# A change to a kernel

A Trainium2 kernel in Tile. Each change is traced through the code before it is run; then its result is given, and at the end why.

## The inputs

From the reference program:

~~~python
D_MODEL = 1024
BATCH = 1
SEQ = 256
DEPTH = 1
CTX_LEN = 256
GRID_W = 64
N_HEADS = 8
HEAD_DIM = 64
D_ATTN = N_HEADS * 2 * HEAD_DIM
D_HYENA = D_MODEL
SHORT_CONV = 3
FILTER_EMB = 33
FILTER_ORDER = 64
DECAY_TARGET = 1e-2
FAST_DECAY_PCT = 0.3
SLOW_DECAY_PCT = 1.5
D_FF = 2816
ROPE_THETA = 10000.0
Q_BLOCK = 128
N_MOD = 9
N_PROJ = 3 * D_HYENA + 3 * D_ATTN + 2 * D_MODEL
SPLITS = (3 * D_HYENA, 3 * D_HYENA + D_ATTN, 3 * D_HYENA + 2 * D_ATTN, 3 * D_HYENA + 3 * D_ATTN)
EPS = 1e-6
RWKV_HEAD = 64
RWKV_HEADS = 8
RWKV_DIM = RWKV_HEADS * RWKV_HEAD
W_LORA = 64
A_LORA = 64
G_LORA = 128
DECAY_SCALE = math.exp(-0.5)
LNX_EPS = 64e-5
ATT_HEADS = 8
ATT_KV_HEADS = 2
ATT_HEAD = 64
ATT_DIM = ATT_HEADS * ATT_HEAD
KV_DIM = ATT_KV_HEADS * ATT_HEAD
WINDOW = 128
BLOCK = 128
NEG_INF = -1e30
N_EXPERTS = 16
CAPACITY_FACTOR = 2
EXPERT_FF = 1024
NORM_EPS = 1e-6
RWKV_COLS = 3 * RWKV_DIM + G_LORA + 2 * W_LORA + 2 * A_LORA
_drawn_inputs = setup_inputs
def setup_inputs(seed=0):
    out = dict(first_inputs(seed))
    for name, value in second_inputs(seed + 1).items():
        if name != "x":
            out[name + "_2"] = value
    return out
def setup_inputs(seed=0):
    import zlib
    import numpy as np
    out = dict(_drawn_inputs(seed))
    spreads = {}
    factors = {'norm_g': 3.218,
     'hy_conv_b': 47.46,
     'filt_b1': 5.152,
     'filt_b2': 4.894,
     'filt_b3': 3.166,
     'filt_freq': 8.0,
     'lambda_q1': 5.025,
     'lambda_k1': 7.134,
     'subln_g': 92.349,
     'w_up_f_2': 3.54,
     'w_up_b_2': 3.886,
     'k_k_2': 200.0,
     'ln_x_b_2': 7.825,
     'attn_sink_2': 14.864,
     'a_up_f_2': 2.703,
     'a_up_b_2': 2.935,
     'k_a_2': 3.783,
     'ln_x_w_2': 2.955}
    for name, (base, spread) in spreads.items():
        noise = np.random.default_rng([zlib.crc32(name.encode()), seed]).standard_normal(out[name].shape)
        drawn = base * np.exp(spread * noise) if base else spread * noise
        out[name] = jnp.asarray(drawn.astype(out[name].dtype))
    for name, factor in factors.items():
        out[name] = (out[name] * factor).astype(out[name].dtype)
    return out
~~~

## The kernel

This version passes the check below. Parts that the changes do not touch are left out, as marked.

~~~python
import itertools
import math
from contextlib import ExitStack
import numpy as np
import concourse.bass as bass
import concourse.tile as tile
from concourse import mybir
F32 = mybir.dt.float32
F32R = mybir.dt.float32r
BF16 = mybir.dt.bfloat16
U32 = mybir.dt.uint32
I32 = mybir.dt.int32
# ... lines 13 to 16 left out
T = 256
D = 1024
KT = 8
# ... lines 20 to 24 left out
ROUND = 12582912.0
DECAY = math.exp(-0.5)
# ... lines 27 to 35 stand in the diff
    ("c", 8), ("c_ctx", 8), ("b_ada", 72), ("norm_g", 48), ("hy_conv_w", 72), ("hy_conv_b", 24),
    ("hy_bias", 8), ("subln_g", 1), ("norm_mix_g_2", 8), ("mu_prev_2", 15), ("mu_next_2", 15),
# ... lines 38 to 46 left out
class Net:
    def __init__(self, tc, A, out, tap=None):
        self.tc, self.nc, self.A, self.out = tc, tc.nc, A, out
# ... lines 50 to 60 left out
        self.junk = self.cst.tile([128, 1], F32, name="junk")
        self.eps = self.cst.tile([128, 1], F32, name="eps")
        nc.vector.memset(self.eps, EPS)
    def pool(self, name, bufs, space=None, side=None, es=None):
# ... lines 65 to 75 left out
        self.ps = self.pool(name, 1, space=PSUM, es=self.psx)
    def pt(self, tag, shape):
        return self.ps.tile(shape, F32, name=tag, tag=tag, bufs=self.banks[tag])
    def p(self, name, i=0, n=1):
        o = _PVO[name] + i
        return self.pv[:, o:o + n]
# ... lines 82 to 85 left out
    def aux(self, shape):
        return self.pt("aux" if "aux" in self.banks else "a0", shape)
    def weight_pool(self, n_raw, n_split):
        if hasattr(self, "wes"):
            self.wes.close()
        self.wes = ExitStack()
        self.n_raw, self.n_split = n_raw, n_split
        self.wp = self.pool(f"wp{n_raw}{n_split}", 1, side="left", es=self.wes)
    def weights(self, src, ring=False):
        nc = self.nc
        kt, cols = src.shape[1:]
        raw = self.raw_tile() if ring else self.wp.tile([128, kt, cols], F32, name="raw", tag="raw", bufs=self.n_raw)
# ... lines 98 to 113 left out
        for _ in self.gemm_steps(*args, **kw):
            pass
    def gemm_steps(self, src, x, n, consume, c0=0, c1=None, steps=1, ring=False):
        i = 0
        for c in range(c0, src.shape[0] if c1 is None else c1):
            hi, lo = self.weights(src[c], ring)
            kt, w = src.shape[2:]
            for m in range(w // 128):
                ps = self.mm([128, n])
                s = slice(m * 128, m * 128 + 128)
                for k in range(kt):
                    self.mm3(ps, (hi[:, k, s], lo[:, k, s]), (x[0][:, k, :], x[1][:, k, :]), k == 0, k == kt - 1)
                    if k < kt - 1 and (k + 1) % (kt // steps) == 0:
                        yield
                consume(i, ps)
                i += 1
                yield
    @staticmethod
    def run(steps):
        for _ in steps:
            pass
    @staticmethod
    def weave(main, side, per=1):
        for _ in main:
            for _ in range(per):
# ... lines 139 to 145 stand in the diff
    def rstd(self, parts):
        nc = self.nc
        r = self.wk.tile([128, 1], F32, name="rstd", tag="rstd", bufs=6)
# ... lines 149 to 151 left out
        nc.scalar.activation(out=r, in_=parts, func=AF.Sqrt, scale=1.0 / D, bias=self.eps)
        nc.vector.reciprocal(out=r, in_=r)
        return r
    def stats(self, n=1):
        return [self.wk.tile([128, 4], F32, name="stat", tag="stat", bufs=8) for _ in range(n)]
# ... lines 157 to 160 left out
    def row(self, a, pool, tag):
# ... lines 162 to 164 left out
            out.append(pool.tile([128, 512], F32, name="row", tag=tag, bufs=2))
# ... lines 166 to 172 left out
        for tt, d in enumerate(diag):
            self.nc.tensor.matmul(out=ps[:, tt * 128:tt * 128 + 128], lhsT=s[tt][:, k * 128:k * 128 + 128], rhs=d, start=True, stop=True)
    def ada_start(self):
        nc = self.nc
        self.sc = self.wk.tile([128, 8, 2], F32, name="sc")
        for v, nm in enumerate(("c", "c_ctx")):
            nc.scalar.activation(out=self.sc[:, :, v], in_=self.p(nm, 0, 8), func=AF.Silu)
        self.mods = self.wk.tile([128, 72, 2], F32, name="mods")
        self.nlam = self.wk.tile([128, 1], F32, name="nlam")
    def ada_raw(self, chunk, q, half, pool, bufs):
        raw = pool.tile([128, 4, 256], F32, name="araw", tag="araw", bufs=bufs)
        self.nc.sync.dma_start(out=raw, in_=self.A["w_ada"][chunk * 4 + q, :, half * 4:half * 4 + 4, :])
        return raw
    def ada_pe(self, chunk, q, pool):
        nc = self.nc
        ps = self.at([2, 256])
        for half in range(2):
            raw = self.ada_raw(chunk, q, half, pool, 10)
            for k in range(4):
                nc.tensor.matmul(out=ps, lhsT=self.sc[:, half * 4 + k, :], rhs=raw[:, k, :], start=(half + k == 0),
                                 stop=(half * 4 + k == 7))
        row = pool.tile([2, 256], F32, name="arow", tag="arow", bufs=2)
        nc.vector.tensor_copy(out=row, in_=ps)
        pc = self.mm([128, 2, 2])
        for m in range(2):
            nc.tensor.matmul(out=pc[:, m, :], lhsT=row[:, m * 128:m * 128 + 128], rhs=self.ident[0:2, 0:2], start=True, stop=True)
# ... lines 199 to 205 stand in the diff
            for v, acc in enumerate(accs):
                ps = self.aux([128, 2])
                for m in range(2):
                    nc.tensor.matmul(out=ps[:, m:m + 1], lhsT=acc[:, m * 128:m * 128 + 128], rhs=self.ones[:, 0:1],
                                     start=True, stop=True)
                o = chunk * 8 + q * 2
                nc.vector.tensor_tensor(out=self.mods[:, o:o + 2, v], in0=ps, in1=self.p("b_ada", o, 2), op=ALU.add)
# ... lines 213 to 219 stand in the diff
                        if half + k == 0:
                            nc.vector.tensor_scalar(out=acc, in0=raw[:, k, :], scalar1=c, scalar2=None, op0=ALU.mult)
                        else:
                            nc.vector.scalar_tensor_tensor(out=acc, in0=raw[:, k, :], scalar=c, in1=acc, op0=ALU.mult, op1=ALU.add)
                if half and late:
                    finish(*late.pop())
                yield
# ... lines 227 to 232 stand in the diff
                                            in1=self.p("norm_g", g * 8, 8), op0=ALU.add, op1=ALU.mult)
        return a
    def post_row(self, pool, tag, v, g, gate, factor):
        a = self.wk.tile([128, 8], F32, name="coef", tag="coef", bufs=2)
# ... lines 237 to 249 stand in the diff
    def prenorm(self, s, v, g, shift, scale, squares, h):
        nc = self.nc
        a = self.pre_coef(v, g, scale)
        diag = [self.diagonal(self.rstd(squares[tt][:, 0:2])) for tt in range(2)]
        yield
        for k in range(KT):
            ps = self.at([128, T])
            self.turned(ps, s, k, diag)
            t = self.wk.tile([128, T], F32, name="nt", tag="nt", bufs=3)
            b = self.mods[:, shift * 8 + k, v:v + 1]
# ... lines 260 to 265 left out
    def ffn_hidden(self, l, h, y, n, pl, side=iter(())):
        nc = self.nc
        w_in = self.A[f"w_ff_in{l}"]
        done = 0
        for part, nt in enumerate(FF_PARTS):
            hid = [pl.tile([128, nt, n], F32R, name=f"hid{i}", tag=f"hid{i}") for i in "hl"]
            for j in range(0, nt, 2):
# ... lines 273 to 275 left out
                for i, w in enumerate((wg, wu)):
                    for m in range(2):
                        ps = self.pt(("mm", "at")[i], [128, n])
                        c_ = slice(m * 128, m * 128 + 128)
                        for k in range(KT):
                            self.mm3(ps, (w[0][:, k, c_], w[1][:, k, c_]), (h[0][:, k, :], h[1][:, k, :]), k == 0, k == KT - 1)
                        if i == 0:
                            a.append(pl.tile([128, n], F32, name="act", tag="act", bufs=2))
                            nc.scalar.activation(out=a[m], in_=ps, func=AF.Silu)
# ... lines 285 to 291 stand in the diff
            for c in range(2):
                w = self.weights(self.A[f"w_ff_out{l}{part}"][c])
                for tt in range(n // 128):
                    ps = self.out_tile(hid, w, tt)
                    o = y[:, tt, c * 512:c * 512 + 512]
                    if part == 0:
# ... lines 298 to 304 stand in the diff
        t = slice(tt * 128, tt * 128 + 128)
# ... lines 306 to 320 stand in the diff
        self.wk_es = ExitStack()
        self.wk = self.pool("wk", 1, side="left", es=self.wk_es)
        self.sx = self.cst.tile([128, 2, D], F32, name="sx")
        self.xs = [self.sx[:, tt, :] for tt in range(2)]
        self.weight_pool(3, 2)
        self.filt_es = ExitStack()
        pf = self.pool("filt", 1, side="left", es=self.filt_es)
        self.h_es = ExitStack()
        hp = self.pool("h", 1, side="right", es=self.h_es)
        pair = lambda: [hp.tile([128, KT, 2 * T], F32R, name=f"h{q}", tag=f"h{q}") for q in "hl"]
        self.pair = pair
        cut = [slice(0, T), slice(T, 2 * T)]
        part = lambda x, i: [q[:, :, cut[i]] for q in x]
        self.u = pf.tile([128, KT, T], F32, name="u")
        self.x1 = [pf.tile([128, T], F32, name=f"x1{m}") for m in range(2)]
        es = ExitStack()
        pl = self.pool("ffn0", 1, es=es, side="right")
        yt = pl.tile([128, 4, D], F32, name="y")
        y = yt.rearrange("p a d -> p (a d)").rearrange("p (k t) -> p k t", k=KT)
# ... lines 340 to 345 stand in the diff
            for i, q in enumerate((1, 0)):
                self.ada_pe(q, 0, tmp)
                nc.sync.dma_start(out=(self.sx, ctx)[i], in_=self.A["xc"][i])
            for i in range(2):
                sums = self.stats(2)
                for tt in range(2):
                    for n in range(2):
                        self.square_sum(x[2 * i + tt][:, n * 512:n * 512 + 512], sums[tt][:, n:n + 1], n + tt == 0)
                diag += [self.diagonal(self.rstd(st[:, 0:2]), tmp) for st in sums]
            h = pair()
            for q in range(4):
                for k in (2 * q, 2 * q + 1):
                    ps = self.mm([128, 2 * T])
                    self.turned(ps, x, k, diag)
                    if k % 2:
# ... lines 361 to 369 stand in the diff
                                               op0=ALU.add, op1=ALU.mult)
                for j in range(2):
                    k = 2 * q + j
                    for i in range(2):
                        t = self.wk.tile([128, T], F32, name="nt", tag="nt", bufs=3)
                        nc.scalar.activation(out=t, in_=y[:, k, cut[i]], func=AF.Identity, scale=a[:, j, i:i + 1],
# ... lines 376 to 384 stand in the diff
        ctx = []
        for tt in range(2):
            ctx.append(pl.tile([128, D], F32, name="ctx", tag="araw", bufs=2))
            nc.sync.dma_start(out=ctx[tt], in_=self.A["xc"][1, :, tt])
# ... lines 389 to 405 stand in the diff
    def filters(self, pl, pf, h3):
# ... lines 407 to 413 stand in the diff
            yield from self.hyena_filter(pl, h3, n, dft)
    def dft_table(self, pl, i, eng=None):
        raw = pl.tile([128, 2, T], F32, name="dftr", tag="dec", bufs=1)
        self.nc.scalar.dma_start(out=raw, in_=self.A["dft"][:, i])
        t = [pl.tile([128, 2, T], F32R, name=f"dft{i}{q}") for q in "hl"]
        self.split(raw, t[0], t[1], eng)
        return t
    def filter_mlp(self, pl, h3):
        nc = self.nc
        tmp = lambda nm: pl.tile([128, 256], F32, name=nm, tag=nm, bufs=1)
        f = pl.tile([128, 2, 256], F32, name="w4", tag="w4").rearrange("p a b -> p (a b)")[0:64, 0:208]
        nc.scalar.dma_start(out=f, in_=self.A["fpk"])
        z = tmp("habs0")[0:33]
        nc.scalar.dma_start(out=z, in_=self.A["zT"])
        a, n = tmp("habs1")[0:64], tmp("delta")[0:64]
        h = z
        for i in range(3):
            ps = self.aux([64, T])
            k = h.shape[0]
            nc.tensor.matmul(out=ps, lhsT=f[0:k, i * 64:i * 64 + 64], rhs=h, start=True, stop=True)
            nc.vector.tensor_scalar(out=a, in0=ps, scalar1=f[:, 192 + i:193 + i], scalar2=f[:, 195:196],
                                    op0=ALU.add, op1=ALU.mult)
            nc.vector.tensor_scalar(out=n, in0=a, scalar1=1.0 / (2.0 * math.pi), scalar2=ROUND, op0=ALU.mult, op1=ALU.add)
            nc.vector.tensor_scalar(out=n, in0=n, scalar1=ROUND, scalar2=None, op0=ALU.subtract)
            nc.vector.scalar_tensor_tensor(out=a, in0=n, scalar=-TWO_PI_HI, in1=a, op0=ALU.mult, op1=ALU.add)
            nc.vector.scalar_tensor_tensor(out=a, in0=n, scalar=-TWO_PI_LO, in1=a, op0=ALU.mult, op1=ALU.add)
            nc.vector.tensor_scalar(out=a, in0=a, scalar1=3.1415925, scalar2=-3.1415925, op0=ALU.min, op1=ALU.max)
            h = tmp("dec")[0:64] if i < 2 else h3
            nc.scalar.activation(out=h, in_=a, func=AF.Sin)
            yield
        pr = tmp("delta")[0:64, 0:2]
        for i in range(2):
            nc.vector.tensor_tensor(out=pr[:, i:i + 1], in0=f[:, 196 + 2 * i:197 + 2 * i], in1=f[:, 197 + 2 * i:198 + 2 * i],
                                    op=ALU.mult)
        ps = self.aux([128, 2])
        nc.tensor.matmul(out=ps, lhsT=self.ones[0:64, :], rhs=pr, start=True, stop=True)
        e = tmp("habs1")[:, 0:2]
        nc.scalar.activation(out=e, in_=ps, func=AF.Exp)
        nc.vector.tensor_tensor(out=self.nlam, in0=e[:, 1:2], in1=e[:, 0:1], op=ALU.subtract)
        nc.vector.tensor_scalar(out=self.nlam, in0=self.nlam, scalar1=-0.2, scalar2=None, op0=ALU.add)
        yield
    def hyena_filter(self, pl, h3, n, dft):
# ... lines 456 to 458 left out
        part = lambda nm: [pl.tile([128, 2, 256], F32R, name=f"{nm}{i}", tag=f"{nm}{i}") for i in "hl"]
        tmp = lambda nm: pl.tile([128, 256], F32, name=nm, tag=nm, bufs=1)
# ... lines 461 to 465 left out
        ab = []
# ... lines 467 to 485 left out
        K, rn = self.hy[n // 2]
# ... lines 487 to 505 left out
    def hyena_conv(self, pl, n, dft, u, ypre):
        nc = self.nc
        C, S, CT, ST = dft
        K, rn = self.hy[n]
        part = lambda nm: [pl.tile([128, 2, 512], F32R, name=f"{nm}{i}", tag=f"{nm}{i}") for i in "hl"]
        ut = part("ut")
        for tt in range(2):
# ... lines 513 to 534 left out
        for j in range(4):
# ... lines 536 to 541 left out
            ch = n * 4 + j
# ... lines 543 to 546 left out
    def short_conv(self, ps, ch, out):
        nc = self.nc
        w = lambda j: self.p("hy_conv_w", j * 24 + ch)
        nc.scalar.activation(out=out, in_=ps, func=AF.Identity, scale=w(1), bias=self.p("hy_conv_b", ch))
        nc.vector.scalar_tensor_tensor(out=out[:, 1:T], in0=ps[:, 0:T - 1], scalar=w(0), in1=out[:, 1:T], op0=ALU.mult, op1=ALU.add)
        nc.vector.scalar_tensor_tensor(out=out[:, 0:T - 1], in0=ps[:, 1:T], scalar=w(2), in1=out[:, 0:T - 1], op0=ALU.mult, op1=ALU.add)
    def rope(self, pl, ps, tab, hi, lo):
# ... lines 554 to 561 left out
    def mixer_z(self, g):
        hx = [x[:, :, 0:T] for x in self.h]
        def keep(m, ps):
            self.short_conv(ps, 8 + 2 * g + m, self.x1[m])
        def mul(m, ps):
            t = self.u[:, 2 * g + m, :]
            self.short_conv(ps, 16 + 2 * g + m, t)
            self.nc.vector.tensor_tensor(out=t, in0=t, in1=self.x1[m], op=ALU.mult)
        yield from self.gemm_steps(self.A["w_in"], hx, T, keep, 4 + g, 5 + g)
        yield from self.gemm_steps(self.A["w_in"], hx, T, mul, 8 + g, 9 + g)
    def mixer(self):
# ... lines 573 to 575 left out
        hx = [x[:, :, 0:T] for x in h]
        with ExitStack() as es:
            pl = self.pool("mix", 1, es=es, side="right")
            yh = [pl.tile([128, KT, T], F32R, name=f"yh{i}", tag=f"yh{i}") for i in "hl"]
            with ExitStack() as es2:
                pc = self.pool("hyena", 1, es=es2, side="right")
                u = self.u
                x0 = pc.tile([128, KT, T], F32, name="x0")
                dft = []
                for i in range(4):
# ... lines 586 to 594 stand in the diff
                for m in range(KT):
# ... lines 596 to 607 stand in the diff
            def kvq(g, kk, qq, v):
                hi, lo = self.weights(w[16 + g])
                for m in range(2):
                    ps = self.mm([128, 2 * T])
                    s = slice(m * 128, m * 128 + 128)
# ... lines 613 to 616 left out
                    t = [pa.tile([128, 2 * T], F32R, name=f"k{q}", tag=f"k{q}", bufs=3) for q in "hl"]
# ... lines 618 to 622 left out
                    t = [pa.tile([128, T], F32R, name=f"q{q}", tag=f"q{q}", bufs=3) for q in "hl"]
# ... lines 624 to 664 left out
            row = self.post_row(pl, "row", 0, 3, 5, 1.0)
            sums = self.stats(2)
            for c in range(4):
                hi, lo = self.weights(self.A["w_o"][c])
                o = slice(c * 256, c * 256 + 256)
                for tt in range(2):
                    ps = self.mm([128, 256])
                    t = slice(tt * 128, tt * 128 + 128)
                    for k in range(KT):
                        self.mm3(ps, (mix[0][:, k, t], mix[1][:, k, t]), (hi[:, k, :], lo[:, k, :]), k == 0, k == KT - 1)
# ... lines 675 to 680 stand in the diff
        self.weight_pool(4, 3)
        with ExitStack() as es:
            pl = self.pool("ffn1", 1, es=es, side="right")
            h = [pl.tile([128, KT, T], F32R, name=f"h{q}") for q in "hl"]
            self.run(self.prenorm(self.xs, 0, 4, 6, 7, self.squares, h))
            y = pl.tile([128, 2, D], F32, name="y")
# ... lines 687 to 695 stand in the diff
        psq = self.aux([128, 2, T])
        for m in range(2):
            q, k = qq[m], kk[m]
            pT = [pa.tile([128, 4, T], F32R, name=f"pT{i}", tag=f"pT{i}", bufs=2) for i in "hl"]
            for qt in range(2):
                st = pa.tile([128, 4], F32, name="st", tag="st", bufs=4)
                p = []
                for mp in range(2):
                    r = slice(64 * mp, 64 * mp + 64)
# ... lines 705 to 725 left out
            sq = self.wk.tile([128, T], F32, name="sq", tag="nt", bufs=3)
# ... lines 727 to 745 left out
        A = self.A
# ... lines 747 to 750 left out
        h = [ph.tile([128, KT, T], F32R, name=f"h2{q}") for q in "hl"]
# ... lines 752 to 803 left out
        self.raw = self.pool("moe_raw", 1, side="right", es=self.raw_es)
        self.count = itertools.count()
        pc = self.pool("route_const", 1, side="right", es=self.raw_es)
        for nm, shape in (("iota", [128, T + 4]), ("stack", [128, 320]), ("slotmask", [16, 128])):
# ... lines 808 to 816 left out
            mg = [pr.tile([128, KT, T], F32R, name=f"mg{q}") for q in "hl"]
# ... lines 818 to 863 left out
        for nm, shape in (("rc", [128, 6, 128]), ("r64", [128, 9, 64]), ("d8", [128, 8])):
# ... lines 865 to 881 left out
        A = self.A
# ... lines 883 to 910 left out
            sq = self.wk.tile([128, T], F32, name="sq", tag="nt", bufs=3)
# ... lines 912 to 914 left out
            t = self.wk.tile([128, T], F32, name="nt", tag="nt", bufs=3)
# ... lines 916 to 930 left out
    def lanes(self, pl, ur, q, kv, fill):
        nc = self.nc
        slots = []
        for i in range(4):
            L = {"i": i}
# ... lines 936 to 986 left out
        W, kr, Wv, t0, t1 = (L[x] for x in ("W", "kr", "Wv", "t0", "t1"))
        kb, rb = c4(kr[:, 0, :]), c4(kr[:, 1, :])
        bb, kh, ab, ak, hb, hk, bt, kt = (L[x] for x in ("bb", "kh", "ab", "ak", "hb", "hk", "bt", "kt"))
        wl, wm, f = L["sm"][:, 0:4], L["sm"][:, 4:8], L["sm"][:, 8:12]
        last = 63 if d == 0 else 0
        ps = PS([128, 2, T])
        for tt in range(2):
# ... lines 994 to 1036 left out
        ps = PS([128, 2, 4, 64])
# ... lines 1038 to 1068 left out
        ps = PS([128, 4, 64])
# ... lines 1070 to 1079 left out
    def mm_heads(self, ps, w, x, start=True, stop=True):
# ... lines 1081 to 1087 left out
        ab, N, NT, P = L["ab"], c4(L["W"][:, 0, :]), c4(L["W"][:, 1, :]), c4(L["Wv"])
        cp, nt, t = (L[x] for x in ("cp", "nt", "sub"))
# ... lines 1090 to 1100 left out
        ps = self.pt(f"a{L['i']}", [128, 4, 8, 8])
# ... lines 1102 to 1116 left out
        ps = self.pt(f"a{L['i']}", [64, 4, 128])
# ... lines 1118 to 1139 left out
        sq = L["t0"].rearrange("p (c t) -> p c t", c=4)
# ... lines 1141 to 1146 left out
        ps = PS([128, T])
# ... lines 1148 to 1159 left out
        ps = PS([128, T])
# ... lines 1161 to 1163 left out
        ps = PS([128, T])
# ... lines 1165 to 1176 left out
        ps = self.pt(f"a{L['i']}", [128, 2, 128])
        for tt in range(2):
# ... lines 1179 to 1214 left out
    def moe(self):
        nc = self.nc
        A = self.A
# ... lines 1218 to 1220 left out
        E, CAP = 16, 32
        col = pm.tile([128, 2, 8], F32, name="col")
        self.sp = self.pool("moe_split", 1, es=es, side="left")
        self.raw2 = self.pool("moe_raw2", 1, es=es, side="left")
# ... lines 1225 to 1232 stand in the diff
            nc.scalar.activation(out=self.junk, in_=ss[:, 1, 0:1], func=AF.Exp, scale=-1.0)
            nc.vector.reciprocal(out=ss[:, 0, :], in_=ss[:, 1, :])
# ... lines 1235 to 1244 left out
            last = nc.vector.tensor_tensor(out=aff, in0=aff, in1=st[:, 1, :].unsqueeze(2).broadcast_to([128, 2, E]), op=ALU.mult)
# ... lines 1246 to 1266 left out
            P = pr.tile([128, 2, 4, E, 8], F32R, name="P2", tag="P2")
            rows = {}
            def gather(p, rds):
                if p not in rows:
                    rows[p] = [self.pt(tag, [128, 4, E, 8]) for tag in (("mm", "mm"), ("a0", "a0"), ("a1", "a1"), ("a2", "a3"))[p]]
                for j in range(2):
                    for q in range(2):
                        for tt in range(2):
                            self.tc.keep_in_program_order(nc.tensor.matmul(
                                out=rows[p][j][:, rds], lhsT=h[p][:, q, tt, j * 128:j * 128 + 128], rhs=P[:, tt, rds], start=(q + tt == 0),
                                stop=(q + tt == 2)))
            for rd in range(4):
                s = slice(rd * 8, rd * 8 + 8)
                nc.vector.max(out=val[:, s], in_=at)
                nc.vector.max_index(out=iu[:, s], in_max=val[:, s], in_values=at)
                if rd < 3:
                    nc.vector.match_replace(out=at, in_to_replace=val[:, s], in_values=at, imm_value=-1.0)
                nc.vector.tensor_copy(out=top[:, 0, s], in_=iu[:, s])
# ... lines 1285 to 1293 stand in the diff
                    for tt in range(2):
                        nc.scalar.activation(out=d[:, tt], in_=ps, func=AF.Abs, bias=self.iota[:, T + 2 + tt:T + 3 + tt])
                    nc.scalar.activation(out=P[:, :, rd], in_=d, func=AF.Relu, scale=-1.0, bias=self.ones[:, 0:1])
                else:
                    for tt in range(2):
                        nc.vector.tensor_scalar(out=P[:, tt, rd], in0=ps, scalar1=self.iota[:, T + tt:T + tt + 1], scalar2=None,
                                                op0=ALU.is_equal)
            for p in (1, 2):
                gather(p, slice(0, 2))
# ... lines 1303 to 1331 left out
        def hidden(e):
            gu = gus.pop(e)
            pt = self.pt("pt", [128, KT, 2, CAP])
# ... lines 1335 to 1371 left out
        for e in range(E):
# ... lines 1373 to 1382 left out
            hid = hidden(e)
# ... lines 1384 to 1388 left out
        gfin, sq = [self.raw_tile().rearrange("p k c -> p (k c)") for _ in range(2)]
        nc.gpsimd.dma_start(out=gfin, in_=A["gfin"][0:1].partition_broadcast(128))
        sums = {0: [acc[0][0], acc[1][0]]}
# ... lines 1392 to 1394 left out
        for n, _ in enumerate(down):
# ... lines 1396 to 1403 left out
        nc.scalar.activation(out=r, in_=r, func=AF.Sqrt, scale=1.0 / D, bias=self.eps)
        nc.vector.reciprocal(out=r, in_=r)
        for s in (slice(0, 512), slice(512, 1024)):
# ... lines 1407 to 1410 left out
            nc.scalar.activation(out=x, in_=x, func=AF.Copy, scale=r[:, 1:2])
# ... lines 1412 to 1419 stand in the diff
        n = next(self.count) - RAW - 12
        pool, bufs = (self.raw, RAW) if n < 0 or n % (RAW + RAW2) >= RAW2 else (self.raw2, RAW2)
        return pool.tile([128, 4, 256], F32, name="raw", tag="raw", bufs=bufs)
    def expert_mm(self, src, e, x, out, last=False):
        nc = self.nc
        for n in range(4):
            ps = self.pt("eps", [64, 256])
            k0 = 0
            for kt in LAST if last and n == 3 else (4, 4):
                raw = self.raw_tile()[:, 0:kt, :]
# ... lines 1430 to 1450 left out
def pack(w, cols):
    r, c = w.shape
    return w.reshape(r // 128, 128, c // cols, cols).transpose(2, 1, 0, 3)
def layout(inputs):
    I = {k: np.asarray(v) for k, v in inputs.items()}
    A = {}
    A["pv"] = np.concatenate([cols(I[nm], w) for nm, w in _PV], axis=1)
    A["ident"] = np.eye(128, dtype=np.float32)
    xc = np.concatenate([I["x"][0], I["ctx"][0]], axis=0)
    A["xc"] = xc.reshape(2, 2, 128, D).transpose(0, 2, 1, 3)
    for l in range(2):
        A[f"w_ff_in{l}"] = pack(I["w_ff_in"][0, l], 256)
# ... lines 1463 to 1469 stand in the diff
    vec = [I[nm][0][:, None] for nm in ("filt_b1", "filt_b2", "filt_b3", "filt_freq", "lambda_q1", "lambda_k1",
                                       "lambda_q2", "lambda_k2")]
    pad = np.zeros((64, 8), np.float32)
    A["fpk"] = np.concatenate([w1, I["filt_w2"][0], I["filt_w3"][0]] + vec + [pad], axis=1)
    A["filt_w4"] = I["filt_w4"][0]
# ... lines 1475 to 1491 left out
    for nm in ("exp_w_gate_2", "exp_w_up_2", "exp_w_down_2"):
        A[nm] = I[nm][0].reshape(16, KT, 128, 4, 256).transpose(0, 3, 2, 1, 4).reshape(64, 128, KT, 256)
# ... lines 1494 to 1552 left out
~~~

## The check

Each version is built for the chip and then run in the instruction-level simulator with its race detector on. The run must end, and the outputs must be finite and agree with the reference within bounds. A version can fail by a data race, a semaphore race, a deadlock, NaN or inf, wrong values, a read of memory that it has not written, or a refusal by the build. The simulator fills memory that was never written with NaN and refuses most reads of bytes that still belong to an earlier tile. Tile gives a tile its slot at its first write; tiles of one tag take their slots in the order in which the code first writes them, while other ready work may be reordered; a deadlock over slots is found when the kernel is built.

## Change 1, to the kernel above

~~~diff
--- before.py
+++ after.py
@@ -27,9 +27,15 @@
 RAW, RAW2, NSPLIT, NLOW = 27, 8, 3, 3
 BUFS = 1
 DIAG = 2
+WEAVE = 4, 3, 1
+NORM = 3
+SQJ = 1
+START = 9
+SIDE = 1, 1, 3
+ADA, ADAN = ((1, 3), (0, 3)), (1, 2, 2, 0)
 CUT = 512
 LAST = 4, 2, 2
-WARM = 7, 2, 2, 0, 4
+WARM = 4, 4, 0, 8, 4
 FILL, FILL_RATE = 4, 0.3
 HEADS = (slice(0, 64), slice(64, 128))
 _PV = [
@@ -139,7 +145,7 @@
                 next(side, None)
     def square_sum(self, x, out, table=False):
         nc = self.nc
-        junk = self.wk.tile([128, 512], BF16, name="sqj", tag="sqj", bufs=1)
+        junk = self.wk.tile([128, 512], BF16, name="sqj", tag="sqj", bufs=SQJ)
         nc.scalar.activation(out=junk[:, 0:x.shape[-1]], in_=x, func=AF.Square, accum_out=out)
         if table:
             nc.scalar.activation(out=self.junk, in_=junk[:, 0:1], func=AF.Sqrt)
@@ -199,7 +205,7 @@
         o = chunk * 8 + q * 2
         nc.vector.tensor_tensor(out=self.mods[:, o:o + 2, :], in0=pc,
                                 in1=self.p("b_ada", o, 2).unsqueeze(2).broadcast_to([128, 2, 2]), op=ALU.add)
-    def ada_steps(self, items, pool):
+    def ada_steps(self, items, pool, bufs=2):
         nc = self.nc
         late = []
         def finish(chunk, q, accs):
@@ -213,7 +219,7 @@
         for chunk, q, nv in items:
             accs = [pool.tile([128, 256], F32, name="acc", tag="acc", bufs=4) for _ in range(nv)]
             for half in range(2):
-                raw = self.ada_raw(chunk, q, half, pool, 2)
+                raw = self.ada_raw(chunk, q, half, pool, bufs)
                 for v, acc in enumerate(accs):
                     for k in range(4):
                         c = self.sc[:, half * 4 + k, v:v + 1]
@@ -227,6 +233,32 @@
             late.append((chunk, q, accs))
         finish(*late.pop())
         yield
+    def ada_rows(self, pool):
+        self.scr = [pool.tile([128, D], F32, name=f"scr{v}", tag=f"K{'rs'[v]}0") for v in range(2)]
+        for v, nm in enumerate(("c", "c_ctx")):
+            self.nc.sync.dma_start(out=self.scr[v], in_=self.A[nm][0:1].partition_broadcast(128))
+            self.nc.scalar.activation(out=self.scr[v], in_=self.scr[v], func=AF.Silu)
+    def ada_late(self, pool, rows):
+        nc = self.nc
+        junk = pool.tile([128, 512], BF16, name="ajunk")
+        self.ada_rows(rows)
+        yield
+        for chunk in range(2, 9):
+            nv = 2 if chunk < 5 else 1
+            part = pool.tile([128, 2, 8, 2], F32, name="apart", tag="apart", bufs=2)
+            for j in range(8):
+                raw = pool.tile([128, D], F32, name="araw", tag="araw", bufs=2)
+                nc.sync.dma_start(out=raw, in_=self.A["w_adat"][(chunk - 2) * 8 + j])
+                for n in range(2):
+                    s = slice(n * 512, n * 512 + 512)
+                    for v in range(nv):
+                        nc.vector.scalar_tensor_tensor(out=junk, in0=raw[:, s], scalar=1.0, in1=self.scr[v][:, s], op0=ALU.mult,
+                                                       op1=ALU.mult, accum_out=part[:, n, j, v:v + 1])
+                    yield
+            m = part[:, 0, :, 0:nv]
+            nc.vector.tensor_tensor(out=m, in0=m, in1=part[:, 1, :, 0:nv], op=ALU.add)
+            nc.vector.tensor_tensor(out=self.mods[:, chunk * 8:chunk * 8 + 8, 0:nv], in0=m,
+                                    in1=self.p("b_ada", chunk * 8, 8).unsqueeze(2).broadcast_to([128, 8, nv]), op=ALU.add)
     def pre_coef(self, v, g, scale):
         a = self.wk.tile([128, 8], F32, name="coef", tag="coef", bufs=2)
         self.nc.vector.scalar_tensor_tensor(out=a, in0=self.mods[:, scale * 8:scale * 8 + 8, v], scalar=1.0,
@@ -237,13 +269,13 @@
         self.nc.vector.scalar_tensor_tensor(out=a, in0=self.mods[:, gate * 8:gate * 8 + 8, v], scalar=factor,
                                             in1=self.p("norm_g", g * 8, 8), op0=ALU.mult, op1=ALU.mult)
         return self.row(a, pool, tag)
-    def postnorm(self, s, y, sums, squares):
-        nc = self.nc
-        for tt in range(2):
+    def postnorm(self, s, y, sums, squares, which=(0, 1)):
+        nc = self.nc
+        for tt in which:
             r = self.rstd(sums[tt])
             for n in range(2):
                 c = slice(n * 512, n * 512 + 512)
-                nc.vector.scalar_tensor_tensor(out=s[tt][:, c], in0=y[:, tt, c], scalar=r, in1=s[tt][:, c], op0=ALU.mult, op1=ALU.add)
+                nc.vector.scalar_tensor_tensor(out=s[tt][:, c], in0=y[tt][n], scalar=r, in1=s[tt][:, c], op0=ALU.mult, op1=ALU.add)
                 if squares:
                     self.square_sum(s[tt][:, c], squares[tt][:, n:n + 1])
                 yield
@@ -285,7 +317,8 @@
                         else:
                             nc.vector.tensor_tensor(out=a[m], in0=a[m], in1=ps, op=ALU.mult)
                             self.split(a[m], hid[0][:, j + m, :], hid[1][:, j + m, :])
-                        next(side, None)
+                        for _ in range(SIDE[0] if i * 2 + m < 2 or j + 2 < nt else SIDE[1]):
+                            next(side, None)
             done += nt
             if part == len(FF_PARTS) - 1:
                 return hid
@@ -298,7 +331,8 @@
                         nc.scalar.copy(out=o, in_=ps)
                     else:
                         nc.vector.tensor_tensor(out=o, in0=o, in1=ps, op=ALU.add)
-                    next(side, None)
+                    for _ in range(SIDE[2]):
+                        next(side, None)
     def out_tile(self, hid, w, tt):
         ps = self.mm([128, 512])
         n = hid[0].shape[1]
@@ -306,15 +340,15 @@
         for k in range(n):
             self.mm3(ps, (hid[0][:, k, t], hid[1][:, k, t]), (w[0][:, k, :], w[1][:, k, :]), k == 0, k == n - 1)
         return ps
-    def ffn_last(self, w, hid, y, t0, row, sums):
-        nc = self.nc
-        for c in range(2):
-            for tt in range(2):
+    def ffn_last(self, w, hid, y, t0, row, sums, out):
+        nc = self.nc
+        for tt in range(2):
+            for c in range(2):
                 ps = self.out_tile(hid, w[c], t0 + tt)
                 o = y[:, t0 + tt, c * 512:c * 512 + 512]
                 nc.vector.tensor_tensor(out=o, in0=o, in1=ps, op=ALU.add)
                 self.square_sum(o, sums[tt][:, c:c + 1], c + tt == 0)
-                nc.vector.tensor_tensor(out=o, in0=o, in1=row[c], op=ALU.mult)
+                nc.vector.tensor_tensor(out=out[tt][c], in0=o, in1=row[c], op=ALU.mult)
                 yield
     def first_ffn(self):
         nc = self.nc
@@ -340,6 +374,8 @@
         self.ada_start()
         with ExitStack() as es2:
             tmp = self.pool("start", 1, es=es2, side="right")
+            self.warm(tmp)
+            self.busy(START)
             ctx = tmp.tile([128, 2, D], F32, name="ctx")
             x = self.xs + [ctx[:, tt, :] for tt in range(2)]
             diag = []
@@ -361,9 +397,13 @@
                         nc.scalar.copy(out=y[:, k, :], in_=ps)
                     else:
                         nc.vector.tensor_copy(out=y[:, k, :], in_=ps)
-                if q:
-                    self.ada_pe(1, q, tmp)
-                    self.ada_pe(0, q, tmp)
+                for i in (1, 0):
+                    if (i, q) not in ADA and q:
+                        self.ada_pe(i, q, tmp)
+                if q == 0:
+                    steps = self.ada_steps([(*x, 2) for x in ADA], tmp, 10)
+                for _ in range(ADAN[q]):
+                    next(steps, None)
                 a = self.wk.tile([128, 2, 2], F32, name="coef", tag="coef", bufs=2)
                 nc.vector.scalar_tensor_tensor(out=a, in0=self.mods[:, 8 + 2 * q:10 + 2 * q, :], scalar=1.0,
                                                in1=self.p("norm_g", 2 * q, 2).unsqueeze(2).broadcast_to([128, 2, 2]),
@@ -376,9 +416,8 @@
                                              bias=self.mods[:, k, i:i + 1])
                         self.split(t, h[0][:, k, cut[i]], h[1][:, k, cut[i]])
         pl = self.pool("ffn0h", 1, es=es, side="right")
-        items = [(ch, q, 2 if ch < 5 else 1) for ch in range(2, 9) for q in range(4)]
         h3 = pf.tile([64, T], F32, name="h3")
-        side = itertools.chain(self.ada_steps(items, pl), self.filter_mlp(pl, h3), self.filters(pl, pf, h3))
+        side = itertools.chain(self.ada_late(pl, pf), self.filter_mlp(pl, h3), self.filters(pl, pf, h3))
         hid = self.ffn_hidden(0, h, yt, 2 * T, pl, side)
         for _ in side:
             pass
@@ -389,17 +428,20 @@
         def norms(i, sums):
             s = (self.xs, ctx)[i]
             sq = self.stats(2)
-            yield from self.postnorm(s, yt[:, 2 * i:2 * i + 2, :], sums, sq)
+            yield from self.postnorm(s, out[i], sums, sq)
             yield from self.prenorm(s, i, 2, 3, 4, sq, part(self.h, i))
         w = [self.weights(self.A[f"w_ff_out0{len(FF_PARTS) - 1}"][c]) for c in range(2)]
         sums = self.stats(4)
-        self.run(self.ffn_last(w, hid, yt, 0, self.post_row(pl, "act", 0, 1, 2, 0.5), [x[:, 0:2] for x in sums[0:2]]))
+        out = [[[pl.tile([128, 512], F32, name="ym", tag=f"y{j}{k}") for k in "hl"] for j in "ab"] for _ in range(2)]
+        self.run(self.ffn_last(w, hid, yt, 0, self.post_row(pl, "act", 0, 1, 2, 0.5), [x[:, 0:2] for x in sums[0:2]], out[0]))
         self.h = pair()
         row = self.post_row(pl, "act", 1, 1, 2, 0.5)
-        self.weave(norms(0, [x[:, 0:2] for x in sums[0:2]]), self.ffn_last(w, hid, yt, 2, row, [x[:, 0:2] for x in sums[2:4]]))
+        side = norms(0, [x[:, 0:2] for x in sums[0:2]])
+        self.weave(self.ffn_last(w, hid, yt, 2, row, [x[:, 0:2] for x in sums[2:4]], out[1]), side, NORM)
+        self.run(side)
         side = norms(1, [x[:, 0:2] for x in sums[2:4]])
         for g in range(2):
-            self.weave(self.mixer_z(g), side, 4)
+            self.weave(self.mixer_z(g), side, WEAVE[0])
         for _ in side:
             pass
         es.close()
@@ -407,7 +449,7 @@
         dft = [self.dft_table(pl, i) for i in range(2)]
         self.tcol = pl.tile([128, 2], F32, name="tcol")
         self.nc.scalar.dma_start(out=self.tcol, in_=self.A["tcol"])
-        self.hy = [([pf.tile([128, 2, 512], F32, name=f"K{i}{n}") for i in "rs"], pf.tile([128, 4], F32, name=f"rn{n}"))
+        self.hy = [([pf.tile([128, 2, 512], F32, name=f"K{i}{n}", tag=f"K{i}{n}") for i in "rs"], pf.tile([128, 4], F32, name=f"rn{n}"))
                    for n in range(2)]
         yield
         for n in range(4):
@@ -586,9 +628,9 @@
                     dft.append(self.dft_table(pc, i))
                 convs = [self.hyena_conv(pc, n, dft, u, u) for n in range(2)]
                 for g in range(2, 4):
-                    self.weave(self.mixer_z(g), convs[0], 2)
+                    self.weave(self.mixer_z(g), convs[0], WEAVE[1])
                 side = itertools.chain(*convs)
-                self.weave(self.gemm_steps(w, hx, T, lambda m, ps: self.short_conv(ps, m, x0[:, m, :]), 0, 4), side, 2)
+                self.weave(self.gemm_steps(w, hx, T, lambda m, ps: self.short_conv(ps, m, x0[:, m, :]), 0, 4), side, WEAVE[2])
                 for _ in side:
                     pass
                 self.tap("ypre", u)
@@ -596,12 +638,11 @@
                     nc.vector.tensor_tensor(out=u[:, m, :], in0=u[:, m, :], in1=x0[:, m, :], op=ALU.mult)
                     self.split(u[:, m, :], yh[0][:, m, :], yh[1][:, m, :])
             self.filt_es.close()
-            self.weight_pool(3, 2)
             p2 = self.pool("mix2", 1, es=es, side="right")
             o = [p2.tile([128, KT, T], F32R, name=f"o{i}") for i in "hl"]
             pa = self.pool("att", 1, es=es, side="right")
             rope = pa.tile([128, 4, T], F32, name="rope")
-            nc.scalar.dma_start(out=rope, in_=self.A["rope"])
+            nc.gpsimd.dma_start(out=rope, in_=self.A["rope"])
             self.sub = pa.tile([128, 1], F32, name="sub")
             nc.vector.tensor_scalar(out=self.sub, in0=self.p("subln_g"), scalar1=0.8, scalar2=None, op0=ALU.mult)
             values = lambda: [pa.tile([128, 4, 256], F32R, name=f"v{q}", tag=f"v{q}", bufs=2) for q in "hl"]
@@ -675,6 +716,7 @@
                     self.square_sum(ps, sums[tt][:, c:c + 1], c + tt == 0)
                     nc.vector.tensor_tensor(out=y[:, tt, o], in0=ps, in1=row[c // 2][:, c % 2 * 256:c % 2 * 256 + 256], op=ALU.mult)
             self.squares = self.stats(2)
+            y = [[y[:, tt, c * 512:c * 512 + 512] for c in range(2)] for tt in range(2)]
             self.run(self.postnorm(self.xs, y, sums, self.squares))
         self.h_es.close()
     def second_ffn(self):
@@ -687,9 +729,14 @@
             hid = self.ffn_hidden(1, h, y, T, pl)
             w = [self.weights(self.A[f"w_ff_out1{len(FF_PARTS) - 1}"][c]) for c in range(2)]
             sums = [x[:, 0:2] for x in self.stats(2)]
-            self.run(self.ffn_last(w, hid, y, 0, self.post_row(pl, "row", 0, 5, 8, 0.5), sums))
+            out = [[pl.tile([128, 512], F32, name=f"ym{tt}{c}") for c in range(2)] for tt in range(2)]
+            last = self.ffn_last(w, hid, y, 0, self.post_row(pl, "row", 0, 5, 8, 0.5), sums, out)
             self.squares = self.stats(2)
-            self.run(self.postnorm(self.xs, y, sums, self.squares))
+            for _ in range(3):
+                next(last)
+            self.run(self.postnorm(self.xs, out, sums, self.squares, [0]))
+            self.run(last)
+            self.run(self.postnorm(self.xs, out, sums, self.squares, [1]))
     def attend(self, pa, qq, kk, v, g, o):
         nc = self.nc
         raw_o = pa.tile([128, 2, T], F32, name="rawo", tag="rawo", bufs=1)
@@ -1225,8 +1272,7 @@
         self.left = None
         with ExitStack() as es2:
             pr = self.pool("route", 1, es=es2, side="right")
-            self.idle = pr.tile([128, 512], BF16, name="idle")
-            nc.gpsimd.memset(self.idle, 1.0)
+            self.warm(pr)
             ss = pr.tile([128, 2, 2], F32, name="rr")
             nc.vector.tensor_reduce(out=ss[:, 0, :], in_=self.ss, axis=AX.X, op=ALU.add)
             nc.scalar.activation(out=ss[:, 1, :], in_=ss[:, 0, :], func=AF.Sqrt, scale=1.0 / D, bias=self.eps)
@@ -1285,9 +1331,12 @@
                 sel = sels[rd % 2]
                 nc.vector.tensor_tensor(out=sel, in0=top[:, 0, s].unsqueeze(1).broadcast_to([16, E, 8]),
                                         in1=self.slotmask.rearrange("p (e s) -> p e s", e=E), op=ALU.mult)
-                self.busy(WARM[rd])
+                if rd == 0:
+                    self.busy(WARM[3])
                 ps = self.pt(("a2", "a3")[rd % 2], [128, E, 8])
                 self.tc.keep_in_program_order(nc.tensor.matmul(out=ps, lhsT=self.ones[0:16, :], rhs=sel, start=True, stop=True))
+                if rd < 3:
+                    self.busy(WARM[rd])
                 if rd == 2:
                     gather(0, slice(0, 2))
                 if rd < 3:
@@ -1412,8 +1461,11 @@
             nc.scalar.dma_start(out=self.out[0, 128:256, s], in_=x)
         es.close()
         self.raw_es.close()
+    def warm(self, pool):
+        self.idle = pool.tile([128, 512], BF16, name="idle")
+        self.nc.gpsimd.memset(self.idle, 1.0)
     def busy(self, n):
-        ps = self.pt("a0", [128, 512])
+        ps = self.aux([128, 512])
         for _ in range(n):
             self.tc.keep_in_program_order(self.nc.tensor.matmul(out=ps, lhsT=self.idle[:, 0:128], rhs=self.idle, start=True, stop=True))
     def raw_tile(self):
@@ -1463,7 +1515,10 @@
         for part, nt in enumerate(FF_PARTS):
             a = 128 * sum(FF_PARTS[:part])
             A[f"w_ff_out{l}{part}"] = pack(I["w_ff_out"][0, l, a:a + 128 * nt], 512)
-    for nm in ("w_ada", "w_in", "w_hy_out", "w_da_out", "w_o"):
+    A["w_ada"] = pack(I["w_ada"][0, :, 0:2 * D], 256)
+    A["w_adat"] = I["w_ada"][0, :, 2 * D:].T.reshape(56, 128, D)
+    A["c"], A["c_ctx"] = (I[nm].reshape(1, D) for nm in ("c", "c_ctx"))
+    for nm in ("w_in", "w_hy_out", "w_da_out", "w_o"):
         A[nm] = pack(I[nm][0], 256)
     w1 = np.zeros((64, 64), np.float32)
     w1[:33] = I["filt_w1"][0]
~~~

### Trace

1. Hunks in order.
- Constants: `WEAVE`, `NORM`, `SQJ`, `START`, `SIDE`, `ADA`, `ADAN`; `WARM` becomes 4,4,0,8,4.
- `sqj` bufs = `SQJ` = 1, unchanged.
- `ada_steps` takes `bufs` for tag `araw`.
- New `ada_rows` and `ada_late`: tags `Kr0`/`Ks0` in `pf`; `ajunk`, `apart`, `araw` in `pl`.
- `postnorm` takes `which` and nested `y[tt][n]`.
- `ffn_hidden` pulls the side `SIDE` times.
- `ffn_last` loops tt outside c and writes to `out`.
- `first_ffn`: `warm`, `busy(9)`, the `ADA` steps, `ada_late`, `out` on tags `yah`..`ybl`, a reversed weave.
- K tiles get explicit tags.
- Mixer: weave rates, no second `weight_pool(3, 2)`, `rope` DMA moved to gpsimd, `y` as nested views.
- `second_ffn`: four `ym` tiles, split postnorm.
- `moe`: `self.warm(pr)`, `busy` moved around `ps`; `busy` uses `aux`.
- `layout`: `w_ada` cut to 2D, new `w_adat`, `c`, `c_ctx`.

2. Are the `ADA` steps finished before use? Items are (1,3,2) and (0,3,2). The yields are: item 0 half 0, item 0 half 1, item 1 half 0, item 1 half 1 (after `finish` of item 0), and one after the last `finish`. That is 5. `ADAN` pulls 1, 2, 2, 0, so the fifth falls at q=2. At q=3 the coefficient reads `mods[:, 14:16]`, written by finish(1,3), and the bias reads `mods[:, 6]` and `mods[:, 7]`, written by finish(0,3). For q=1 and 2 `ada_pe` runs for i=1 and 0 before the coefficient. q=0 was done before the loop. All 8 pairs are covered. The comprehension's `x` has its own scope, so the list `x` survives. The loop variable `i` is rebound before its later use.

3. `w_ada` is now packed from 2048 columns, 8 blocks of 256. The largest index `chunk * 4 + q` is 1*4+3 = 7. No printed call passes a chunk of 2 or more to `ada_raw` now.

4. Layout of `w_adat`: `[:, 2D:].T` is [7168, 1024], reshaped to 56 x 128 x 1024. Block (chunk-2)*8+j, row p, is output column chunk*1024 + j*128 + p. The result goes to `mods[:, chunk*8+j]` at partition p, the same place the old `finish` used (o = chunk*8+2q, plus m). First block: chunk 2, j 0 gives 0. Last: chunk 8, j 7 gives 55. Each product is raw times `scr[v]` along the free dimension, which is the contraction index. Two halves of 512 are summed by `m = part[:, 0] + part[:, 1]`, then `b_ada` is added. For chunks 5 to 8 nv is 1 and only `0:1` is read, so the unwritten v=1 column stays unread. All 16*nv accumulators of `part` are written before the add. As before, `mods` for v=1 is missing only from chunk 5 up; printed readers with v=1 use chunks 2, 3 and 4.

5. Are the operands legal? `scalar_tensor_tensor` has SBUF inputs `raw` and `scr`, both starting at partition 0, so the quadrant warning does not bite. The output `junk` is BF16, but the sum goes to `part`, F32. The Trainium skill gives the Vector engine FP32 compute, so rounding of `junk` is not in the sum. Whether the builder objects to a BF16 main output beside an F32 accumulator is not printed; the value accumulated is F32. `scr` is filled by a broadcast DMA, with the same form as the `gfin` load: a [1,1024] row to [128,1024]. Then Silu runs in place. Both are ordered by Tile.

6. `scr` lives in slots `Kr0` and `Ks0`: 1024 F32 = 4096 bytes, equal to [128,2,512]. The K tiles are first written inside `hyena_filter`, which the chain runs after `ada_late` ends. The last reader of `scr` is at chunk 8, j 7. The K write then waits on its release. No early reader of K exists.

7. Is `mods` chunk 2 ready at `post_row(..., 1, 2, 0.5)`? `for _ in side: pass` drains the chain first. `ada_late` has 1 + 112 yields against 57 before; the rate only moves work. `next(side, None)` on `iter(())` in the second FFN is harmless.

8. `out` in `first_ffn`: two sets on four tags in `pl`, whose default is one buffer. `out[0][tt][c]` and `out[1][tt][c]` share a slot. `ffn_last` for t0=0 writes all of `out[0]`. Then `weave(ffn_last(..., out[1]), side, 3)` runs the main step first: it writes `out[1][0][0]` in tag `yah` before the code has reached the read `y[0][0]` of `out[0][0][0]`. Is that a slot deadlock? The multiply needs the slot, and the slot needs the postnorm add of tt=0, n=0. That add needs `r` from `sums[0]` (both columns written by the first run), `out[0][0][0]` and `xs`. None of these needs the blocked multiply. Its `sqj` successor comes after main's own `square_sum(o)`, which precedes the multiply and reads only `yt`. `rstd` has 6 slots. So the reading add is ready work that may be placed ahead, and no cycle forms. Tile assigns the slot at first write, so both `tile()` calls being early does no harm.

9. Remaining trips: after main step 1 the side takes postnorm (0,0), (0,1), (1,0). Main step 2 writes `yal`, read at (0,1). Main step 3 writes `ybh`, read at (1,0). The side then has long passed (1,1) when step 4 writes `ybl`. All are ordinary WAR waits. `self.run(side)` finishes `h` columns 0:T before `mixer_z(0)`.

10. Stats: 4 + 2 + 2 = 8 slots of `stat`, bufs 8. No ninth tile is allocated before the earlier ones are dead.

11. `second_ffn`: three `next(last)` give (0,0), (0,1), (1,0). `postnorm(..., [0])` reads `out[0]` and `sums[0]`, both columns complete. The rest gives (1,1), then `[1]`. The `squares` slots are filled for both tt. The pool grows by 8 KiB; its total cannot be formed because `FF_PARTS` is not printed.

12. Space in `start`: `acc` 4 KiB and `idle` 1 KiB more, around 57 KiB in all. `ffn0h` takes its place afterwards and loses `acc` (4 KiB) for `ajunk` (1 KiB) and `apart` (256 B). Lines that would show `ya`/`yb` in `hyena_filter` are left out. If those tags are its [128,2,256] parts, `ym` at 2 KiB adds nothing; that is left open.

13. Mixer: `weight_pool(3, 2)` had the same counts as the pool still open, so `self.wp` is live, below `filt` on the left. `filt_es.close()` removes the top only. `convs[0]` touches u chunks 0 to 3, made in `first_ffn`; `convs[1]` is reached only after `mixer_z(2)` and `mixer_z(3)`. The `y` comprehension reads the old `y` before rebinding.

14. `busy(9)`: `idle` is memset by gpsimd in SBUF, then matmul BF16 into [128,512] F32, one bank, through `aux`, whose tag `filter_mlp` resolves in that phase too. Nobody reads it and each matmul starts and stops. In `moe`, `busy(0)` at rd=2 makes a tile without a write, which holds no slot. The moved matmuls write `aux`/`a0` while `sel` results are in `a2`/`a3`; `gather` for a0 comes after the loop. The kept order follows program order without a backward need.

15. Weighing: no certain fault was found. The riskiest new access is the write to `out[1][0][0]` ahead of the read of `out[0][0][0]`; it closes on the add in `postnorm`, which depends only on `sums[0]`, `xs` and `out[0]`. Remaining doubt lies with unseen space totals and the BF16 output beside the accumulator. The forecast is a pass.

Verdict before the run: it passes the check (chance of passing: 77 in 100).

### Result

The version passed the check.

## Why change 1 passed

A near version read memory that it had not written, or went out of bounds:

~~~text
RuntimeError: Attempt to read data for sbuf tensor mods_93 (id: 17) accessed memory that's uninitialized
~~~

From that version to this one (the hunks that bear on the fault; 14 others are left out):

~~~diff
--- before.py
+++ after.py
@@ -28,7 +28,10 @@
 BUFS = 1
 DIAG = 2
+WEAVE = 4, 3, 1
+NORM = 3
+SQJ = 1
 START = 9
-ADAN = (3, 0, 0, 0)
-ADA = ((1, 3), (0, 3))
+SIDE = 1, 1, 3
+ADA, ADAN = ((1, 3), (0, 3)), (1, 2, 2, 0)
 CUT = 512
 LAST = 4, 2, 2
~~~

The easiest place to break is the hand-pulled generator `steps` in `first_ffn`. `ada_steps` writes `self.mods` only in `finish`, one item late. For the two `ADA` items, pull 3 ends after half 0 of (0, 3), pull 4 runs `finish` for (1, 3), and pull 5 runs it for (0, 3).

`ADAN` = `(1, 2, 2, 0)` gives 1, then 3, then 5 pulls by q=2. At q=3 the coefficient reads `self.mods[:, 14:16, :]` and the bias reads columns 6 and 7, all written by then. Pairs outside `ADA` come from `ada_pe`.

The near version had `ADAN = (3, 0, 0, 0)`. Its three pulls at q=0 never reach either `finish`, so at q=3 columns 14 to 15 and 6 to 7 of `mods` are unwritten. The message names `mods_93` as uninitialized but not the reader; the coefficient at q=3 is likely the first. Of the differing lines, the `ADAN` one accounts for this.

The deciding rule is that a read needs an earlier write. It comes from the check's statement and the message; the pull count comes from the code. Tile orders accesses that exist and cannot supply a `finish` that was never issued before the read.

The trace in hindsight. The forecast was right. Step 2 decided it: five yields, pulls 1, 2, 2, 0, and both late pairs finished before q=3.

Step 4 is false in "printed readers with v=1 use chunks 2, 3 and 4". The start phase also reads v=1 of chunk 0 (`self.mods[:, k, i:i+1]`) and of chunk 1 (`self.mods[:, 8 + 2 * q:10 + 2 * q, :]`). Both are written, so the conclusion stands.

For this checker the pass settles the BF16 output beside an F32 accumulator in step 5, the slot order of `ym` in step 8, and the unseen space totals in steps 11 and 12. Step 12's guess that `ya`/`yb` are filter tags rests on left-out lines and stays open. Behaviour on the chip is not run.

To carry over. When a generator that writes a shared tile one item late is pulled a fixed number of times between readers, count the yields up to each delayed write and compare the running sum of pulls with the first read of those columns.
